# A change to a kernel

A Trainium2 kernel in Tile. Each change is traced through the code before it is run; then its result is given, and at the end why.

## The inputs

From the reference program:

~~~python
D_MODEL = 1024
BATCH = 1
SEQ = 512
DEPTH = 2
N_MIXERS = 3
POOL_WINDOWS = (2, 4, 8, 16)
POOL_GROUPS = len(POOL_WINDOWS)
POOL_GROUP_DIM = D_MODEL // POOL_GROUPS
SGU_CHUNK = 128
SGU_WIDTH = D_MODEL
SGU_HEAD_DIM = 128
SGU_HEADS = SGU_WIDTH // SGU_HEAD_DIM
MLA_HEADS = 16
MLA_Q_LORA = 256
MLA_KV_LORA = 128
MLA_NOPE = 128
MLA_ROPE = 64
MLA_V = 128
ROPE_THETA = 10000.0
Q_BLOCK = 128
D_FF = 4 * D_MODEL
RMS_EPS = 1e-6
LN_EPS = 1e-5
MAX_POS_OFFSET = 4096
N_POOL_LAYERS = len(range(0, DEPTH, N_MIXERS))
N_SGU_LAYERS = len(range(1, DEPTH, N_MIXERS))
N_MLA_LAYERS = len(range(2, DEPTH, N_MIXERS))
kernel_name = 'hybrid_pool_sgu_mla_decoder'
~~~

The reference program's inputs, by name, type and shape:

~~~text
x: float32 [1, 512, 1024]
c: float32 [1, 1024]
positions: int32 [1, 512]
ada_w: float32 [2, 1024, 6144]
ada_b: float32 [2, 6144]
norm_mix_g: float32 [2, 1024]
norm_mlp_g: float32 [2, 1024]
pool_w: float32 [1, 4, 256, 256]
pool_scale: float32 [1, 1024]
sgu_w_in: float32 [1, 1024, 2048]
sgu_ln_g: float32 [1, 1024]
sgu_ln_b: float32 [1, 1024]
sgu_w_s: float32 [1, 8, 128, 128]
sgu_b_s: float32 [1, 8, 128]
sgu_w_out: float32 [1, 1024, 1024]
mla_w_dq_dkv: float32 [0, 1024, 448]
mla_q_norm_g: float32 [0, 256]
mla_kv_norm_g: float32 [0, 128]
mla_w_uq: float32 [0, 256, 3072]
mla_w_ukv: float32 [0, 128, 4096]
mla_w_o: float32 [0, 2048, 1024]
mlp_w1: float32 [2, 1024, 4096]
mlp_w2: float32 [2, 4096, 1024]
final_g: float32 [1024]
~~~

## The kernel

This version passes the check below.

~~~python
from contextlib import ExitStack
import concourse.bass as bass
import concourse.tile as tile
from concourse import mybir
from concourse._compat import with_exitstack
F32 = mybir.dt.float32
F32R = mybir.dt.float32r
AF = mybir.ActivationFunctionType
ALU = mybir.AluOpType
PSUM = bass.MemoryType.PSUM
P = 128
D = 1024
S = 512
KD = D // P
FF = 4096
HEADS = 8
RMS_EPS = 1e-6
LN_EPS = 1e-5
V_C, V_ADAB, V_MIX, V_MLP, V_PS, V_FG, V_N = 0, 8, 104, 120, 136, 144, 152
AHEAD = 2
ADA_PE = 3
@with_exitstack
def decoder_kernel(ctx: ExitStack, tc: tile.TileContext, xT, vecs, ada, pool_w, w1, w2, w_v, w_u, w_o, wsT, lnp, bs, out):
    nc = tc.nc
    V, A, G, T = nc.vector, nc.scalar, nc.gpsimd, nc.tensor
    cp = ctx.enter_context(tc.tile_pool(name="cp", bufs=1))
    raws = ctx.enter_context(tc.tile_pool(name="raws", bufs=6))
    wts = ctx.enter_context(tc.tile_pool(name="wts", bufs=2))
    xs = ctx.enter_context(tc.tile_pool(name="xs", bufs=8))
    hs = ctx.enter_context(tc.tile_pool(name="hs", bufs=8))
    gs = ctx.enter_context(tc.tile_pool(name="gs", bufs=10))
    fs = ctx.enter_context(tc.tile_pool(name="fs", bufs=10))
    sm = ctx.enter_context(tc.tile_pool(name="sm", bufs=2))
    ps = ctx.enter_context(tc.tile_pool(name="ps", bufs=6, space=PSUM))
    ps2 = ctx.enter_context(tc.tile_pool(name="ps2", bufs=1, space=PSUM))
    def f32(t):
        return t.bitcast(F32)
    vec = cp.tile([P, V_N], F32, name="vec")
    nc.sync.dma_start(vec, vecs)
    ones = cp.tile([P, P], F32, name="ones")
    V.memset(ones, 1.0)
    ident = cp.tile([P, P], F32, name="ident")
    G.memset(ident, 0.0)
    G.affine_select(out=ident, in_=ident, compare_op=ALU.not_equal, fill=1.0, base=0, pattern=[[-1, P]], channel_multiplier=1)
    edge = cp.tile([P, 16], F32, name="edge")
    for t in range(16):
        G.memset(edge[:, t : t + 1], 1.0 / (t + 1))
    ca = cp.tile([P, KD], F32, name="ca")
    A.activation(ca, vec[:, V_C : V_C + KD], AF.Silu)
    mods = [cp.tile([P, 48], F32, name=f"mods{i}") for i in range(2)]
    scl = [[cp.tile([P, KD], F32, name=f"scl{i}{n}") for n in range(2)] for i in range(2)]
    x = []
    for k in range(KD):
        xk = xs.tile([P, S], F32, name=f"x{k}", tag="x")
        x.append(xk)
    for k in range(KD):
        nc.sync.dma_start(x[k], xT[:, k, :])
    def load(src, shape=(8, 256)):
        r = raws.tile([P, shape[0], shape[1]], F32, name="raw", tag="raw")
        nc.sync.dma_start(r, src)
        return r
    def split(r, shape=(8, 256)):
        h = wts.tile([P, shape[0], shape[1]], F32R, name="wh", tag="wh")
        l = wts.tile([P, shape[0], shape[1]], F32R, name="wl", tag="wl")
        A.activation(h, r, AF.Copy)
        V.tensor_tensor(l, r, f32(h), ALU.subtract)
        return h, l
    class Block:
        def __init__(self, src, shape=(8, 256)):
            self.src, self.shape, self.raw, self.hl = src, shape, None, None
        def fetch(self):
            if self.raw is None:
                self.raw = load(self.src, self.shape)
        def get(self):
            if self.hl is None:
                self.fetch()
                self.hl = split(self.raw, self.shape)
            return self.hl
    def ada_group(i, cg, npe):
        r = [load(ada[i, cg, :, 4 * h : 4 * h + 4, :], (4, 512)) for h in range(2)]
        w = lambda k: r[k // 4][:, k % 4, :]
        pm = ps2.tile([P, 4], F32, name="pm", tag="pm")
        acc = sm.tile([P, 512], F32, name="acc", tag="acc")
        for k in range(npe, KD):
            if k == npe:
                V.tensor_scalar(acc, w(k), ca[:, k : k + 1], None, ALU.mult)
            else:
                V.scalar_tensor_tensor(acc, w(k), ca[:, k : k + 1], acc, ALU.mult, ALU.add)
        for j in range(4):
            c = slice(P * j, P * j + P)
            for k in range(npe):
                T.matmul(pm[:, j : j + 1], w(k)[:, c], ca[:, k : k + 1], start=(k == 0), stop=False)
            T.matmul(pm[:, j : j + 1], acc[:, c], ones[:, 0:1], start=(npe == 0), stop=True)
        V.tensor_tensor(mods[i][:, 4 * cg : 4 * cg + 4], pm, vec[:, V_ADAB + 48 * i + 4 * cg : V_ADAB + 48 * i + 4 * cg + 4], ALU.add)
        sec = cg // 2
        if cg % 2 == 1 and sec in (1, 4):
            n = sec // 4
            g0 = (V_MIX, V_MLP)[n] + 8 * i
            V.scalar_tensor_tensor(scl[i][n], mods[i][:, 8 * sec : 8 * sec + 8], 1.0, vec[:, g0 : g0 + 8], ALU.add, ALU.mult)
    def mod(i, sec, k):
        return mods[i][:, 8 * sec + k : 8 * sec + k + 1]
    def rms_bcast():
        acc = fs.tile([P, S], F32, name="ssacc", tag="f")
        for k in range(KD):
            if k == 0:
                A.activation(acc, x[k], AF.Square)
            else:
                sq = fs.tile([P, S], F32, name="sq", tag="f")
                A.activation(sq, x[k], AF.Square)
                V.tensor_tensor(acc, acc, sq, ALU.add)
        pss = ps2.tile([P, 4], F32, name="pss", tag="pm")
        for t in range(4):
            T.matmul(pss[:, t : t + 1], acc[:, P * t : P * t + P], ones[:, 0:1], start=True, stop=True)
        r = rsqrt(pss, 1.0 / D, RMS_EPS, 4)
        diag = fs.tile([P, 4, P], F32, name="diag", tag="f")
        V.tensor_tensor(
            diag, ident.unsqueeze(1).to_broadcast([P, 4, P]), r.unsqueeze(2).to_broadcast([P, 4, P]), ALU.mult
        )
        pr = ps2.tile([P, S], F32, name="pr", tag="pr")
        T.matmul(pr, ones, diag.rearrange("p a b -> p (a b)"), start=True, stop=True)
        return pr
    def rsqrt(src, mul, eps, n):
        v = sm.tile([P, n], F32, name="rv", tag=f"rv{n}")
        V.tensor_scalar(v, src, mul, eps, ALU.mult, ALU.add)
        q = sm.tile([P, n], F32, name="rq", tag=f"rq{n}")
        A.activation(q, v, AF.Sqrt)
        r = sm.tile([P, n], F32, name="rr", tag=f"rr{n}")
        V.reciprocal(r, q)
        t = sm.tile([P, n], F32, name="rt", tag=f"rt{n}")
        V.tensor_tensor(t, v, r, ALU.mult)
        V.tensor_tensor(t, t, r, ALU.mult)
        V.tensor_scalar(t, t, -0.5, 1.5, ALU.mult, ALU.add)
        V.tensor_tensor(r, r, t, ALU.mult)
        return r
    def split_act(src, k, bias, pool, tag):
        h = pool.tile([P, S], F32R, name=tag + "h", tag=tag + "h")
        l = pool.tile([P, S], F32R, name=tag + "l", tag=tag + "l")
        if bias is None:
            A.activation(h, src, AF.Copy)
            V.tensor_tensor(l, src, f32(h), ALU.subtract)
        else:
            A.activation(h, src, AF.Identity, bias=bias)
            V.scalar_tensor_tensor(l, src, bias, f32(h), ALU.add, ALU.subtract)
        return h, l
    def norm_split(i, n):
        pr = rms_bcast()
        h = []
        for k in range(KD):
            t = fs.tile([P, S], F32, name="ht", tag="f")
            V.scalar_tensor_tensor(t, x[k], scl[i][n][:, k : k + 1], pr, ALU.mult, ALU.mult)
            h.append(split_act(t, k, mod(i, 3 * n, k), hs, "h"))
        return h
    def mm3(o, w, m, first, last):
        (wh, wl), (mh, ml) = w, m
        T.matmul(o, wl, mh, start=first, stop=False)
        T.matmul(o, wh, ml, start=False, stop=False)
        T.matmul(o, wh, mh, start=False, stop=last)
    def cut(hl, k, c):
        return hl[0][:, k, c], hl[1][:, k, c]
    def residual(k, po, gain):
        V.scalar_tensor_tensor(x[k], po, gain, x[k], ALU.mult, ALU.add)
    for cg in (2, 3, 0, 1):
        ada_group(0, cg, ADA_PE)
    pw = Block(pool_w, (8, 256))
    pw.fetch()
    ada_group(0, 4, ADA_PE)
    ada_group(0, 5, ADA_PE)
    pr = rms_bcast()
    gps = cp.tile([P, KD], F32, name="gps")
    V.tensor_tensor(gps, mods[0][:, 16:24], vec[:, V_PS : V_PS + 8], ALU.mult)
    pwh = pw.get()
    for g in range(4):
        win = 2 << g
        pooled = []
        for ct in range(2):
            k = 2 * g + ct
            t = fs.tile([P, S], F32, name="pt", tag="f")
            V.scalar_tensor_tensor(t, x[k], scl[0][0][:, k : k + 1], pr, ALU.mult, ALU.mult)
            h = fs.tile([P, S], F32, name="ph", tag="f")
            A.activation(h, t, AF.Identity, bias=mod(0, 0, k))
            cur, w = h, 1
            while w < win:
                nx = fs.tile([P, S], F32, name="pn", tag="f")
                V.tensor_tensor(nx[:, w:], cur[:, w:], cur[:, : S - w], ALU.add)
                V.tensor_copy(nx[:, :w], cur[:, :w])
                cur, w = nx, 2 * w
            pd = fs.tile([P, S], F32, name="pd", tag="f")
            V.scalar_tensor_tensor(pd, cur, 1.0 / win, h, ALU.mult, ALU.subtract)
            e = win - 1
            V.tensor_tensor(pd[:, :e], cur[:, :e], edge[:, :e], ALU.mult)
            V.tensor_tensor(pd[:, :e], pd[:, :e], h[:, :e], ALU.subtract)
            pooled.append(split_act(pd, k, None, hs, "h"))
        for m in range(2):
            po = ps.tile([P, S], F32, name="po", tag="mm")
            for ct in range(2):
                mm3(po, cut(pwh, 2 * g + ct, slice(P * m, P * m + P)), pooled[ct], ct == 0, ct == 1)
            residual(2 * g + m, po, gps[:, 2 * g + m : 2 * g + m + 1])
    for cg in (8, 9, 6, 7):
        ada_group(0, cg, ADA_PE)
    def mlp(i, extra):
        seq = [("1", b) for b in range(5)]
        for j in range(4):
            seq += [("2", 4 * j + b) for b in range(4)]
            seq += [("1", b) for b in range(4 * j + 5, min(4 * j + 9, 16))]
        blocks = {}
        for kind, b in seq:
            blocks[kind, b] = Block((w1 if kind == "1" else w2)[i, b])
        extra = list(extra)
        per = -(-len(extra) // (len(seq) - 4)) if extra else 0
        at = 0
        h = norm_split(i, 1)
        g = {}
        def prep(n):
            for q in seq[n : n + AHEAD]:
                blocks[q].get()
        n = 0
        for kind, b in seq:
            prep(n)
            n += 1
            hl = blocks[kind, b].get()
            if kind == "1":
                for s in range(2):
                    f = 2 * b + s
                    po = ps.tile([P, S], F32, name="po", tag="mm")
                    for k in range(KD):
                        mm3(po, cut(hl, k, slice(P * s, P * s + P)), h[k], k == 0, k == KD - 1)
                    r = fs.tile([P, S], F32, name="r", tag="f")
                    A.activation(r, po, AF.Relu)
                    q = fs.tile([P, S], F32, name="q", tag="f")
                    G.tensor_tensor(q, r, r, ALU.mult)
                    g[f] = split_act(q, f, None, gs, "g")
            else:
                j, dp = divmod(b, 4)
                for s in range(2):
                    d = 2 * dp + s
                    po = ps.tile([P, S], F32, name="po", tag="mm")
                    for k in range(KD):
                        mm3(po, cut(hl, k, slice(P * s, P * s + P)), g[8 * j + k], k == 0, k == KD - 1)
                    residual(d, po, mod(i, 5, d))
            for _ in range(per):
                if at < len(extra):
                    extra[at]()
                    at += 1
        while at < len(extra):
            extra[at]()
            at += 1
    ex = [lambda cg=cg: ada_group(0, cg, 0) for cg in (10, 11)]
    ex += [lambda cg=cg: ada_group(1, cg, 0) for cg in (2, 3, 0, 1, 4, 5, 8, 9, 6, 7, 10, 11)]
    mlp(0, ex)
    h = norm_split(1, 0)
    lnt = load(lnp.rearrange("(o a b) -> o a b", o=1, a=2).to_broadcast([P, 2, D]), (2, 1024))
    wb = raws.tile([P, 2, HEADS, P], F32, name="wsbs", tag="raw")
    nc.sync.dma_start(wb[:, 0], wsT)
    nc.sync.dma_start(wb[:, 1], bs.rearrange("(o a b) -> o a b", o=1, a=HEADS).to_broadcast([P, HEADS, P]))
    vt = {}
    for ch in range(2):
        vb = [Block(w_v[ch, kh], (4, 512)) for kh in range(2)]
        po = [ps.tile([P, S], F32, name="po", tag="mm") for _ in range(4)]
        for k in range(KD):
            wh, wl = vb[k // 4].get()
            wk = wh[:, k % 4, :], wl[:, k % 4, :]
            for t in range(4):
                c = slice(P * t, P * t + P)
                mm3(po[t], (h[k][0][:, c], h[k][1][:, c]), wk, k == 0, k == KD - 1)
        for t in range(4):
            v = fs.tile([P, S], F32, name="v", tag="f")
            A.activation(v, po[t], AF.Gelu)
            vt[t, ch] = v
    vn = {}
    for t in range(4):
        st = sm.tile([P, 2, V.BN_STATS_DIM], F32, name="st", tag="st")
        for ch in range(2):
            V.bn_stats(st[:, ch, :], vt[t, ch])
        ag = sm.tile([P, V.BN_AGGR_DIM], F32, name="ag", tag="ag")
        V.bn_aggr(ag, st)
        r = rsqrt(ag[:, 1:2], 1.0, LN_EPS, 1)
        for ch in range(2):
            v = vt[t, ch]
            V.tensor_scalar(v, v, ag[:, 0:1], r, ALU.subtract, ALU.mult)
            V.tensor_tensor(v, v, lnt[:, 0, S * ch : S * ch + S], ALU.mult)
            V.tensor_tensor(v, v, lnt[:, 1, S * ch : S * ch + S], ALU.add)
            vn[t, ch] = split_act(v, 0, None, gs, "g")
    u = []
    ub = [Block(w_u[b]) for b in range(4)]
    for b in range(4):
        for q in ub[b : b + AHEAD]:
            q.get()
        for s in range(2):
            po = ps.tile([P, S], F32, name="po", tag="mm")
            for k in range(KD):
                mm3(po, cut(ub[b].get(), k, slice(P * s, P * s + P)), h[k], k == 0, k == KD - 1)
            t = fs.tile([P, S], F32, name="u", tag="f")
            A.activation(t, po, AF.Gelu)
            u.append(t)
    G.affine_select(
        out=wb[:, 0], in_=wb[:, 0], compare_op=ALU.is_ge, fill=0.0, base=0, pattern=[[0, HEADS], [1, P]], channel_multiplier=-1
    )
    wsh = wts.tile([P, HEADS, P], F32R, name="wsh", tag="wh")
    wsl = wts.tile([P, HEADS, P], F32R, name="wsl", tag="wl")
    A.activation(wsh, wb[:, 0], AF.Copy)
    V.tensor_tensor(wsl, wb[:, 0], f32(wsh), ALU.subtract)
    gt = []
    for hd in range(HEADS):
        po = ps.tile([P, S], F32, name="po", tag="mm")
        ch, c0 = hd // 4, P * (hd % 4)
        for t in range(4):
            vh, vl = vn[t, ch]
            mm3(
                po[:, P * t : P * t + P],
                (vh[:, c0 : c0 + P], vl[:, c0 : c0 + P]),
                (wsh[:, hd, :], wsl[:, hd, :]),
                True,
                True,
            )
        V.tensor_tensor(
            po.rearrange("p (a b) -> p a b", a=4), po.rearrange("p (a b) -> p a b", a=4),
            wb[:, 1, hd, :].unsqueeze(1).to_broadcast([P, 4, P]), ALU.add,
        )
        V.tensor_tensor(u[hd], po, u[hd], ALU.mult)
        gt.append(split_act(u[hd], hd, None, hs, "h"))
    ob = [Block(w_o[b]) for b in range(4)]
    for b in range(4):
        for q in ob[b : b + AHEAD]:
            q.get()
        for s in range(2):
            po = ps.tile([P, S], F32, name="po", tag="mm")
            for k in range(KD):
                mm3(po, cut(ob[b].get(), k, slice(P * s, P * s + P)), gt[k], k == 0, k == KD - 1)
            residual(2 * b + s, po, mod(1, 2, 2 * b + s))
    mlp(1, [])
    pr = rms_bcast()
    for k in range(KD):
        o = fs.tile([P, S], F32, name="o", tag="f")
        V.scalar_tensor_tensor(o, x[k], vec[:, V_FG + k : V_FG + k + 1], pr, ALU.mult, ALU.mult)
        nc.sync.dma_start(out[:, k, :], o)
def _lay_out(inp):
    import numpy as np
    def f(name):
        return np.asarray(inp[name], dtype=np.float32)
    def cols(v):
        return v.reshape(-1, P).T
    def tiles(w, kt, ct):
        return w.reshape(kt, P, -1, ct).transpose(2, 1, 0, 3)
    d = {}
    d["xT"] = f("x")[0].T.reshape(KD, P, S).transpose(1, 0, 2)
    d["vecs"] = np.concatenate(
        [cols(f(n)) for n in ("c", "ada_b", "norm_mix_g", "norm_mlp_g", "pool_scale", "final_g")], axis=1
    )
    d["ada"] = np.stack([tiles(w, KD, 512) for w in f("ada_w")])
    d["pool_w"] = f("pool_w")[0].reshape(8, P, 256).transpose(1, 0, 2)
    d["w1"] = np.stack([tiles(w, KD, 256) for w in f("mlp_w1")])
    d["w2"] = np.stack([w.reshape(4, KD, P, 4, 256).transpose(0, 3, 2, 1, 4).reshape(16, P, KD, 256) for w in f("mlp_w2")])
    win = f("sgu_w_in")[0]
    d["w_v"] = win[:, D:].reshape(2, 4, P, 2, 512).transpose(3, 0, 2, 1, 4)
    d["w_u"] = tiles(win[:, :D], KD, 256)
    d["w_o"] = tiles(f("sgu_w_out")[0], KD, 256)
    d["wsT"] = f("sgu_w_s")[0].transpose(2, 0, 1)
    d["lnp"] = np.concatenate([f("sgu_ln_g")[0], f("sgu_ln_b")[0]])
    d["bs"] = f("sgu_b_s")[0].reshape(-1)
    return {k: np.ascontiguousarray(v) for k, v in d.items()}
def kernel(**inputs):
    import concourse.bacc as _bacc
    from concourse.bass_utils import run_bass_kernel_spmd as _run
    nc = _bacc.Bacc("TRN2", target_bir_lowering=False, num_devices=1)
    arrays, args = {}, []
    for name, a in _lay_out(inputs).items():
        arrays[f"in_{name}"] = a
        args.append(nc.dram_tensor(f"in_{name}", a.shape, mybir.dt.from_np(a.dtype), kind="ExternalInput").ap())
    args.append(nc.dram_tensor("out_0", (P, KD, S), F32, kind="ExternalOutput").ap())
    with tile.TileContext(nc) as tc:
        decoder_kernel(tc, *args)
    r = _run(nc, [arrays], core_ids=[0])
    o = r.results[0]["out_0"]
    return o.transpose(2, 1, 0).reshape(1, S, D)
~~~

## The check

Each version is built for the chip and then run in the instruction-level simulator with its race detector on. The run must end, and the outputs must be finite and agree with the reference within bounds. A version can fail by a data race, a semaphore race, a deadlock, NaN or inf, wrong values, a read of memory that it has not written, or a refusal by the build. The simulator fills memory that was never written with NaN and refuses most reads of bytes that still belong to an earlier tile. Tile gives a tile its slot at its first write; tiles of one tag take their slots in the order in which the code first writes them, while other ready work may be reordered; a deadlock over slots is found when the kernel is built.

## Change 1, to the kernel above

~~~diff
--- before.py
+++ after.py
@@ -12,260 +12,346 @@
 D = 1024
 S = 512
 KD = D // P
-FF = 4096
 HEADS = 8
 RMS_EPS = 1e-6
 LN_EPS = 1e-5
+FULL = ((0, S),)
+HALVES = ((0, S // 2), (S // 2, S))
 V_C, V_ADAB, V_MIX, V_MLP, V_PS, V_FG, V_N = 0, 8, 104, 120, 136, 144, 152
+NB_ADA = 24
+def c_sc(n, k):
+    return 24 * n + 2 * k
+def c_sh(n, k):
+    return 24 * n + 2 * k + 1
+def c_g(n, k):
+    return 24 * n + 16 + k
 AHEAD = 2
-ADA_PE = 3
+N_DVE = 4
 @with_exitstack
-def decoder_kernel(ctx: ExitStack, tc: tile.TileContext, xT, vecs, ada, pool_w, w1, w2, w_v, w_u, w_o, wsT, lnp, bs, out):
+def decoder_kernel(ctx: ExitStack, tc: tile.TileContext, xT, vecs, crow, ada0, ada1, pool_w, w1, w2, w_v, w_u, w_o, wsT, lnp, bs, out):
     nc = tc.nc
     V, A, G, T = nc.vector, nc.scalar, nc.gpsimd, nc.tensor
     cp = ctx.enter_context(tc.tile_pool(name="cp", bufs=1))
-    raws = ctx.enter_context(tc.tile_pool(name="raws", bufs=6))
-    wts = ctx.enter_context(tc.tile_pool(name="wts", bufs=2))
+    raws = ctx.enter_context(tc.tile_pool(name="raws", bufs=5))
+    wts = ctx.enter_context(tc.tile_pool(name="wts", bufs=3))
     xs = ctx.enter_context(tc.tile_pool(name="xs", bufs=8))
     hs = ctx.enter_context(tc.tile_pool(name="hs", bufs=8))
     gs = ctx.enter_context(tc.tile_pool(name="gs", bufs=10))
-    fs = ctx.enter_context(tc.tile_pool(name="fs", bufs=10))
+    fs = ctx.enter_context(tc.tile_pool(name="fs", bufs=9))
     sm = ctx.enter_context(tc.tile_pool(name="sm", bufs=2))
     ps = ctx.enter_context(tc.tile_pool(name="ps", bufs=6, space=PSUM))
-    ps2 = ctx.enter_context(tc.tile_pool(name="ps2", bufs=1, space=PSUM))
+    ps2 = ctx.enter_context(tc.tile_pool(name="ps2", bufs=2, space=PSUM))
     def f32(t):
         return t.bitcast(F32)
+    def ftile(name):
+        return fs.tile([P, S], F32, name=name, tag="f")
+    def bank(name):
+        return ps.tile([P, S], F32, name=name, tag="mm")
+    def bank2(name):
+        return ps2.tile([P, S], F32, name=name, tag="pr")
     vec = cp.tile([P, V_N], F32, name="vec")
     nc.sync.dma_start(vec, vecs)
+    x = [xs.tile([P, S], F32, name=f"x{k}", tag="x") for k in range(KD)]
+    for k in range(KD):
+        nc.sync.dma_start(x[k], xT[:, k, :])
     ones = cp.tile([P, P], F32, name="ones")
     V.memset(ones, 1.0)
     ident = cp.tile([P, P], F32, name="ident")
     G.memset(ident, 0.0)
     G.affine_select(out=ident, in_=ident, compare_op=ALU.not_equal, fill=1.0, base=0, pattern=[[-1, P]], channel_multiplier=1)
+    mhalf = cp.tile([P, 4], F32, name="mhalf")
+    G.memset(mhalf, -0.5)
     edge = cp.tile([P, 16], F32, name="edge")
     for t in range(16):
         G.memset(edge[:, t : t + 1], 1.0 / (t + 1))
+    rows = [cp.tile([P, 256], F32, name=f"row{n}") for n in range(2)]
+    for r in rows:
+        G.memset(r, 0.0)
     ca = cp.tile([P, KD], F32, name="ca")
     A.activation(ca, vec[:, V_C : V_C + KD], AF.Silu)
     mods = [cp.tile([P, 48], F32, name=f"mods{i}") for i in range(2)]
     scl = [[cp.tile([P, KD], F32, name=f"scl{i}{n}") for n in range(2)] for i in range(2)]
-    x = []
-    for k in range(KD):
-        xk = xs.tile([P, S], F32, name=f"x{k}", tag="x")
-        x.append(xk)
-    for k in range(KD):
-        nc.sync.dma_start(x[k], xT[:, k, :])
-    def load(src, shape=(8, 256)):
-        r = raws.tile([P, shape[0], shape[1]], F32, name="raw", tag="raw")
+    def mod(i, c):
+        return mods[i][:, c : c + 1]
+    def load(src, a, b):
+        r = raws.tile([P, a, b], F32, name="raw", tag="raw")
         nc.sync.dma_start(r, src)
         return r
-    def split(r, shape=(8, 256)):
-        h = wts.tile([P, shape[0], shape[1]], F32R, name="wh", tag="wh")
-        l = wts.tile([P, shape[0], shape[1]], F32R, name="wl", tag="wl")
-        A.activation(h, r, AF.Copy)
-        V.tensor_tensor(l, r, f32(h), ALU.subtract)
-        return h, l
     class Block:
-        def __init__(self, src, shape=(8, 256)):
-            self.src, self.shape, self.raw, self.hl = src, shape, None, None
+        def __init__(self, src, a=8, b=256):
+            self.src, self.a, self.b, self.raw, self.hl = src, a, b, None, None
         def fetch(self):
             if self.raw is None:
-                self.raw = load(self.src, self.shape)
+                self.raw = load(self.src, self.a, self.b)
         def get(self):
             if self.hl is None:
                 self.fetch()
-                self.hl = split(self.raw, self.shape)
+                a, b, r = self.a, self.b, self.raw
+                h = wts.tile([P, a, b], F32R, name="wh", tag="wh")
+                l = wts.tile([P, a, b], F32R, name="wl", tag="wl")
+                step = -(-a // 2)
+                for q in range(0, a, step):
+                    c = slice(q, min(q + step, a))
+                    A.activation(h[:, c], r[:, c], AF.Copy)
+                    V.tensor_tensor(l[:, c], r[:, c], f32(h)[:, c], ALU.subtract)
+                self.hl = h, l
             return self.hl
-    def ada_group(i, cg, npe):
-        r = [load(ada[i, cg, :, 4 * h : 4 * h + 4, :], (4, 512)) for h in range(2)]
-        w = lambda k: r[k // 4][:, k % 4, :]
-        pm = ps2.tile([P, 4], F32, name="pm", tag="pm")
-        acc = sm.tile([P, 512], F32, name="acc", tag="acc")
-        for k in range(npe, KD):
-            if k == npe:
-                V.tensor_scalar(acc, w(k), ca[:, k : k + 1], None, ALU.mult)
+    def finish_mods(i, b, pm):
+        V.tensor_tensor(mods[i][:, 2 * b : 2 * b + 2], pm, vec[:, V_ADAB + 48 * i + 2 * b : V_ADAB + 48 * i + 2 * b + 2], ALU.add)
+        n, q = divmod(b, 12)
+        if q < 8:
+            g0 = (V_MIX, V_MLP)[n] + 8 * i + q
+            V.scalar_tensor_tensor(scl[i][n][:, q : q + 1], mod(i, 2 * b), 1.0, vec[:, g0 : g0 + 1], ALU.add, ALU.mult)
+    def ada_pe(b):
+        r = load(ada0[b], KD, 256)
+        acc = sm.tile([P, 256], F32, name="acc", tag="acc")
+        for k in range(N_DVE):
+            if k == 0:
+                V.tensor_scalar(acc, r[:, k], ca[:, k : k + 1], None, ALU.mult)
             else:
-                V.scalar_tensor_tensor(acc, w(k), ca[:, k : k + 1], acc, ALU.mult, ALU.add)
-        for j in range(4):
-            c = slice(P * j, P * j + P)
-            for k in range(npe):
-                T.matmul(pm[:, j : j + 1], w(k)[:, c], ca[:, k : k + 1], start=(k == 0), stop=False)
-            T.matmul(pm[:, j : j + 1], acc[:, c], ones[:, 0:1], start=(npe == 0), stop=True)
-        V.tensor_tensor(mods[i][:, 4 * cg : 4 * cg + 4], pm, vec[:, V_ADAB + 48 * i + 4 * cg : V_ADAB + 48 * i + 4 * cg + 4], ALU.add)
-        sec = cg // 2
-        if cg % 2 == 1 and sec in (1, 4):
-            n = sec // 4
-            g0 = (V_MIX, V_MLP)[n] + 8 * i
-            V.scalar_tensor_tensor(scl[i][n], mods[i][:, 8 * sec : 8 * sec + 8], 1.0, vec[:, g0 : g0 + 8], ALU.add, ALU.mult)
-    def mod(i, sec, k):
-        return mods[i][:, 8 * sec + k : 8 * sec + k + 1]
-    def rms_bcast():
-        acc = fs.tile([P, S], F32, name="ssacc", tag="f")
-        for k in range(KD):
-            if k == 0:
-                A.activation(acc, x[k], AF.Square)
-            else:
-                sq = fs.tile([P, S], F32, name="sq", tag="f")
-                A.activation(sq, x[k], AF.Square)
-                V.tensor_tensor(acc, acc, sq, ALU.add)
-        pss = ps2.tile([P, 4], F32, name="pss", tag="pm")
-        for t in range(4):
-            T.matmul(pss[:, t : t + 1], acc[:, P * t : P * t + P], ones[:, 0:1], start=True, stop=True)
-        r = rsqrt(pss, 1.0 / D, RMS_EPS, 4)
-        diag = fs.tile([P, 4, P], F32, name="diag", tag="f")
-        V.tensor_tensor(
-            diag, ident.unsqueeze(1).to_broadcast([P, 4, P]), r.unsqueeze(2).to_broadcast([P, 4, P]), ALU.mult
-        )
-        pr = ps2.tile([P, S], F32, name="pr", tag="pr")
-        T.matmul(pr, ones, diag.rearrange("p a b -> p (a b)"), start=True, stop=True)
-        return pr
+                V.scalar_tensor_tensor(acc, r[:, k], ca[:, k : k + 1], acc, ALU.mult, ALU.add)
+        pr = bank("prow")
+        for k in range(N_DVE, KD):
+            T.matmul(pr[0:1, 0:256], ca[:, k : k + 1], r[:, k], start=(k == N_DVE), stop=False)
+        T.matmul(pr[0:1, 0:256], ones[:, 0:1], acc, start=(N_DVE == KD), stop=True)
+        row = rows[b % 2]
+        A.activation(row[0:1, :], pr[0:1, 0:256], AF.Copy)
+        pm = bank("pm")
+        for j in range(2):
+            T.matmul(pm[:, j : j + 1], row[:, P * j : P * j + P], ones[:, 0:1], start=True, stop=True)
+        finish_mods(0, b, pm[:, 0:2])
+    cb = cp.tile([P, D], F32, name="cb")
+    def ada_dve(i, src, b):
+        r = load(src, 2, D)
+        pm = sm.tile([P, 2], F32, name="pmv", tag="pmv")
+        for j in range(2):
+            V.scalar_tensor_tensor(r[:, j], r[:, j], 1.0, cb, ALU.mult, ALU.mult, accum_out=pm[:, j : j + 1])
+        finish_mods(i, b, pm)
+    class Norm:
+        def __init__(self):
+            self.acc = ftile("ssacc")
+            self.new = {}
+        def add(self, k, lo, hi, eng=None):
+            if lo not in self.new:
+                self.new[lo] = 1
+                A.activation(self.acc[:, lo:hi], x[k][:, lo:hi], AF.Square)
+                return
+            sq = ftile("sq")
+            A.activation(sq[:, lo:hi], x[k][:, lo:hi], AF.Square)
+            (eng or V).tensor_tensor(self.acc[:, lo:hi], self.acc[:, lo:hi], sq[:, lo:hi], ALU.add)
+        def bcast(self, lo, hi):
+            n = (hi - lo) // P
+            pss = bank2("pss")
+            for t in range(n):
+                T.matmul(pss[:, t : t + 1], self.acc[:, lo + P * t : lo + P * t + P], ones[:, 0:1], start=True, stop=True)
+            r = rsqrt(pss[:, 0:n], 1.0 / D, RMS_EPS, n)
+            diag = ftile("diag")
+            V.tensor_tensor(
+                diag[:, lo:hi].rearrange("p (a b) -> p a b", a=n),
+                ident.unsqueeze(1).to_broadcast([P, n, P]),
+                r.unsqueeze(2).to_broadcast([P, n, P]),
+                ALU.mult,
+            )
+            pr = bank2("prb")
+            T.matmul(pr[:, lo:hi], ones, diag[:, lo:hi], start=True, stop=True)
+            return pr
     def rsqrt(src, mul, eps, n):
         v = sm.tile([P, n], F32, name="rv", tag=f"rv{n}")
         V.tensor_scalar(v, src, mul, eps, ALU.mult, ALU.add)
-        q = sm.tile([P, n], F32, name="rq", tag=f"rq{n}")
-        A.activation(q, v, AF.Sqrt)
         r = sm.tile([P, n], F32, name="rr", tag=f"rr{n}")
-        V.reciprocal(r, q)
+        G.tensor_tensor(r, v, mhalf[:, 0:n], ALU.pow)
         t = sm.tile([P, n], F32, name="rt", tag=f"rt{n}")
         V.tensor_tensor(t, v, r, ALU.mult)
         V.tensor_tensor(t, t, r, ALU.mult)
         V.tensor_scalar(t, t, -0.5, 1.5, ALU.mult, ALU.add)
         V.tensor_tensor(r, r, t, ALU.mult)
         return r
-    def split_act(src, k, bias, pool, tag):
-        h = pool.tile([P, S], F32R, name=tag + "h", tag=tag + "h")
-        l = pool.tile([P, S], F32R, name=tag + "l", tag=tag + "l")
-        if bias is None:
-            A.activation(h, src, AF.Copy)
-            V.tensor_tensor(l, src, f32(h), ALU.subtract)
-        else:
-            A.activation(h, src, AF.Identity, bias=bias)
-            V.scalar_tensor_tensor(l, src, bias, f32(h), ALU.add, ALU.subtract)
-        return h, l
-    def norm_split(i, n):
-        pr = rms_bcast()
-        h = []
-        for k in range(KD):
-            t = fs.tile([P, S], F32, name="ht", tag="f")
-            V.scalar_tensor_tensor(t, x[k], scl[i][n][:, k : k + 1], pr, ALU.mult, ALU.mult)
-            h.append(split_act(t, k, mod(i, 3 * n, k), hs, "h"))
-        return h
+    def pair(pool, tag):
+        return tuple(pool.tile([P, S], F32R, name=tag + q, tag=tag + q) for q in "hl")
+    def norm_tile(i, n, k, pr, hl, lo, hi):
+        h, l = hl
+        c = slice(lo, hi)
+        t = ftile("ht")
+        V.scalar_tensor_tensor(t[:, c], x[k][:, c], scl[i][n][:, k : k + 1], pr[:, c], ALU.mult, ALU.mult)
+        A.activation(h[:, c], t[:, c], AF.Identity, bias=mod(i, c_sh(n, k)))
+        V.scalar_tensor_tensor(l[:, c], t[:, c], mod(i, c_sh(n, k)), f32(h)[:, c], ALU.add, ALU.subtract)
+    def split_act(src, hl):
+        h, l = hl
+        A.activation(h, src, AF.Copy)
+        V.tensor_tensor(l, src, f32(h), ALU.subtract)
+        return hl
     def mm3(o, w, m, first, last):
         (wh, wl), (mh, ml) = w, m
         T.matmul(o, wl, mh, start=first, stop=False)
         T.matmul(o, wh, ml, start=False, stop=False)
         T.matmul(o, wh, mh, start=False, stop=last)
-    def cut(hl, k, c):
-        return hl[0][:, k, c], hl[1][:, k, c]
-    def residual(k, po, gain):
-        V.scalar_tensor_tensor(x[k], po, gain, x[k], ALU.mult, ALU.add)
-    for cg in (2, 3, 0, 1):
-        ada_group(0, cg, ADA_PE)
-    pw = Block(pool_w, (8, 256))
+    def cut(hl, *ix):
+        return hl[0][ix], hl[1][ix]
+    def residual(k, po, gain, lo=0, hi=S):
+        V.scalar_tensor_tensor(x[k][:, lo:hi], po[:, lo:hi], gain, x[k][:, lo:hi], ALU.mult, ALU.add)
+    ALL = slice(None)
+    def wcol(hl, k, s):
+        return cut(hl, ALL, k, slice(P * s, P * s + P))
+    def tok(hl, lo, hi):
+        return cut(hl, ALL, slice(lo, hi))
+    nrm = Norm()
+    for k in range(KD):
+        nrm.add(k, 0, S)
+    pr = nrm.bcast(0, S)
+    pw = Block(pool_w)
+    gps = cp.tile([P, KD], F32, name="gps")
+    b0 = cp.tile([P, KD], F32, name="b0")
+    q = []
+    for k in range(KD):
+        win = 2 << (k // 2)
+        xr = ftile("xr")
+        V.tensor_tensor(xr, x[k], pr, ALU.mult)
+        cur, w = xr, 1
+        while w < win:
+            nx = ftile("pn")
+            V.tensor_tensor(nx[:, w:], cur[:, w:], cur[:, : S - w], ALU.add)
+            A.activation(nx[:, :w], cur[:, :w], AF.Copy)
+            cur, w = nx, 2 * w
+        qk = gs.tile([P, S], F32, name="q", tag="gh")
+        V.scalar_tensor_tensor(qk, cur, 1.0 / win, xr, ALU.mult, ALU.subtract)
+        e = win - 1
+        V.tensor_tensor(qk[:, :e], cur[:, :e], edge[:, :e], ALU.mult)
+        V.tensor_tensor(qk[:, :e], qk[:, :e], xr[:, :e], ALU.subtract)
+        q.append(qk)
+    for b in range(4):
+        ada_pe(b)
     pw.fetch()
-    ada_group(0, 4, ADA_PE)
-    ada_group(0, 5, ADA_PE)
-    pr = rms_bcast()
-    gps = cp.tile([P, KD], F32, name="gps")
-    V.tensor_tensor(gps, mods[0][:, 16:24], vec[:, V_PS : V_PS + 8], ALU.mult)
+    for b in range(4, 12):
+        ada_pe(b)
     pwh = pw.get()
+    pooled = []
+    for k in range(KD):
+        win = 2 << (k // 2)
+        sh = mod(0, c_sh(0, k))
+        V.tensor_scalar(b0[:, k : k + 1], sh, float(win), 1.0 / win, ALU.mult, ALU.mult)
+        V.tensor_tensor(b0[:, k : k + 1], b0[:, k : k + 1], sh, ALU.subtract)
+        pd = ftile("pd")
+        A.activation(pd, q[k], AF.Identity, bias=b0[:, k : k + 1], scale=scl[0][0][:, k : k + 1])
+        pooled.append(split_act(pd, pair(hs, "h")))
+    V.tensor_tensor(gps, mods[0][:, c_g(0, 0) : c_g(0, 0) + 8], vec[:, V_PS : V_PS + 8], ALU.mult)
+    nrm = Norm()
     for g in range(4):
-        win = 2 << g
-        pooled = []
-        for ct in range(2):
-            k = 2 * g + ct
-            t = fs.tile([P, S], F32, name="pt", tag="f")
-            V.scalar_tensor_tensor(t, x[k], scl[0][0][:, k : k + 1], pr, ALU.mult, ALU.mult)
-            h = fs.tile([P, S], F32, name="ph", tag="f")
-            A.activation(h, t, AF.Identity, bias=mod(0, 0, k))
-            cur, w = h, 1
-            while w < win:
-                nx = fs.tile([P, S], F32, name="pn", tag="f")
-                V.tensor_tensor(nx[:, w:], cur[:, w:], cur[:, : S - w], ALU.add)
-                V.tensor_copy(nx[:, :w], cur[:, :w])
-                cur, w = nx, 2 * w
-            pd = fs.tile([P, S], F32, name="pd", tag="f")
-            V.scalar_tensor_tensor(pd, cur, 1.0 / win, h, ALU.mult, ALU.subtract)
-            e = win - 1
-            V.tensor_tensor(pd[:, :e], cur[:, :e], edge[:, :e], ALU.mult)
-            V.tensor_tensor(pd[:, :e], pd[:, :e], h[:, :e], ALU.subtract)
-            pooled.append(split_act(pd, k, None, hs, "h"))
         for m in range(2):
-            po = ps.tile([P, S], F32, name="po", tag="mm")
+            d = 2 * g + m
+            po = bank("po")
             for ct in range(2):
-                mm3(po, cut(pwh, 2 * g + ct, slice(P * m, P * m + P)), pooled[ct], ct == 0, ct == 1)
-            residual(2 * g + m, po, gps[:, 2 * g + m : 2 * g + m + 1])
-    for cg in (8, 9, 6, 7):
-        ada_group(0, cg, ADA_PE)
-    def mlp(i, extra):
-        seq = [("1", b) for b in range(5)]
+                mm3(po, wcol(pwh, 2 * g + ct, m), pooled[2 * g + ct], ct == 0, ct == 1)
+            residual(d, po, gps[:, d : d + 1])
+            nrm.add(d, 0, S)
+    def mlp(i, start, extra, final):
+        g = {}
+        def evac(f, po):
+            r = ftile("r")
+            A.activation(r, po, AF.Relu)
+            q = ftile("q")
+            A.activation(q, r, AF.Square)
+            h, l = pair(gs, "g")
+            A.activation(h, r, AF.Square)
+            V.tensor_tensor(l, q, f32(h), ALU.subtract)
+            g[f] = h, l
+        done, h = start(evac)
+        seq = [("1", b) for b in range(done, 5)]
         for j in range(4):
             seq += [("2", 4 * j + b) for b in range(4)]
             seq += [("1", b) for b in range(4 * j + 5, min(4 * j + 9, 16))]
-        blocks = {}
-        for kind, b in seq:
-            blocks[kind, b] = Block((w1 if kind == "1" else w2)[i, b])
+        blocks = {(kd, b): Block((w1 if kd == "1" else w2)[i, b]) for kd, b in seq}
         extra = list(extra)
-        per = -(-len(extra) // (len(seq) - 4)) if extra else 0
+        due = len(extra) / (len(seq) - 6)
         at = 0
-        h = norm_split(i, 1)
-        g = {}
-        def prep(n):
-            for q in seq[n : n + AHEAD]:
-                blocks[q].get()
-        n = 0
-        for kind, b in seq:
-            prep(n)
-            n += 1
-            hl = blocks[kind, b].get()
+        def m2(j, d, po, lo, hi):
+            hl = blocks["2", 4 * j + d // 2].get()
+            for k in range(KD):
+                mm3(po[:, lo:hi], wcol(hl, k, d % 2), tok(g[8 * j + k], lo, hi), k == 0, k == KD - 1)
+            residual(d, po, mod(i, c_g(1, d)), lo, hi)
+        for n, (kind, b) in enumerate(seq):
+            for qb in seq[n : n + 1 + AHEAD]:
+                blocks[qb].get()
+            while at < len(extra) and at < due * n:
+                extra[at]()
+                at += 1
             if kind == "1":
                 for s in range(2):
-                    f = 2 * b + s
-                    po = ps.tile([P, S], F32, name="po", tag="mm")
+                    po = bank("po")
+                    hl = blocks[kind, b].get()
                     for k in range(KD):
-                        mm3(po, cut(hl, k, slice(P * s, P * s + P)), h[k], k == 0, k == KD - 1)
-                    r = fs.tile([P, S], F32, name="r", tag="f")
-                    A.activation(r, po, AF.Relu)
-                    q = fs.tile([P, S], F32, name="q", tag="f")
-                    G.tensor_tensor(q, r, r, ALU.mult)
-                    g[f] = split_act(q, f, None, gs, "g")
-            else:
-                j, dp = divmod(b, 4)
+                        mm3(po, wcol(hl, k, s), h[k], k == 0, k == KD - 1)
+                    evac(2 * b + s, po)
+            elif b < 14:
                 for s in range(2):
-                    d = 2 * dp + s
-                    po = ps.tile([P, S], F32, name="po", tag="mm")
-                    for k in range(KD):
-                        mm3(po, cut(hl, k, slice(P * s, P * s + P)), g[8 * j + k], k == 0, k == KD - 1)
-                    residual(d, po, mod(i, 5, d))
-            for _ in range(per):
-                if at < len(extra):
-                    extra[at]()
-                    at += 1
-        while at < len(extra):
-            extra[at]()
-            at += 1
-    ex = [lambda cg=cg: ada_group(0, cg, 0) for cg in (10, 11)]
-    ex += [lambda cg=cg: ada_group(1, cg, 0) for cg in (2, 3, 0, 1, 4, 5, 8, 9, 6, 7, 10, 11)]
-    mlp(0, ex)
-    h = norm_split(1, 0)
-    lnt = load(lnp.rearrange("(o a b) -> o a b", o=1, a=2).to_broadcast([P, 2, D]), (2, 1024))
+                    d = 2 * (b % 4) + s
+                    m2(b // 4, d, bank("po"), 0, S)
+                    if b >= 12:
+                        for lo, hi in HALVES:
+                            final(d, lo, hi)
+            elif b == 14:
+                pos = {d: bank("po") for d in range(4, 8)}
+                for lo, hi in HALVES:
+                    for d in range(4, 8):
+                        m2(3, d, pos[d], lo, hi)
+                        final(d, lo, hi)
+    def start0(evac):
+        pr = None
+        ab = 12
+        h = [pair(hs, "h") for _ in range(KD)]
+        wk = []
+        w13 = w1[0, 0:3].rearrange("b p k c -> p b (k c)")
+        pos = [bank("po") for _ in range(6)]
+        pr = nrm.bcast(0, S)
+        for k in range(KD):
+            ada_pe(12 + k)
+            if k % 2 == 0:
+                wk.append(Block(w13[:, :, 256 * k : 256 * k + 512], 3, 512))
+            wk[k // 2].get()
+            norm_tile(0, 1, k, pr, h[k], 0, S)
+            hl = wk[k // 2].get()
+            for f in range(6):
+                c0 = 256 * (k % 2) + P * (f % 2)
+                mm3(pos[f], cut(hl, ALL, f // 2, slice(c0, c0 + P)), h[k], k == 0, k == KD - 1)
+        for f in range(6):
+            evac(f, pos[f])
+        return 3, h
+    def cb_load():
+        nc.sync.dma_start(cb, crow.rearrange("(o a) -> o a", o=1).to_broadcast([P, D]))
+        A.activation(cb, cb, AF.Silu)
+    ex = [cb_load]
+    ex += [lambda b=b: ada_dve(0, ada1[0, b - 20], b) for b in range(20, 24)]
+    ex += [lambda b=b: ada_dve(1, ada1[1 + b // 4, b % 4], b) for b in range(24)]
+    nrm = Norm() if False else nrm
+    nrm1 = Norm()
+    mlp(0, start0, ex, nrm1.add)
+    lnt = load(lnp.rearrange("(o a b) -> o a b", o=1, a=2).to_broadcast([P, 2, D]), 2, D)
+    h = [pair(hs, "h") for _ in range(KD)]
+    vt = {}
+    pos = {}
+    for ch in range(2):
+        vb = [Block(w_v[ch, kh], 4, 512) for kh in range(2)]
+        for hf, (lo, hi) in enumerate(HALVES):
+            if ch == 0:
+                pr = nrm1.bcast(lo, hi)
+            ts = (2 * hf, 2 * hf + 1)
+            for t in ts:
+                pos[t] = bank("po")
+            for k in range(KD):
+                if ch == 0:
+                    norm_tile(1, 0, k, pr, h[k], lo, hi)
+                wk = cut(vb[k // 4].get(), ALL, k % 4)
+                for t in ts:
+                    mm3(pos[t], tok(h[k], P * t, P * t + P), wk, k == 0, k == KD - 1)
+            for t in ts:
+                v = ftile("v")
+                A.activation(v, pos[t], AF.Gelu)
+                vt[t, ch] = v
     wb = raws.tile([P, 2, HEADS, P], F32, name="wsbs", tag="raw")
     nc.sync.dma_start(wb[:, 0], wsT)
     nc.sync.dma_start(wb[:, 1], bs.rearrange("(o a b) -> o a b", o=1, a=HEADS).to_broadcast([P, HEADS, P]))
-    vt = {}
-    for ch in range(2):
-        vb = [Block(w_v[ch, kh], (4, 512)) for kh in range(2)]
-        po = [ps.tile([P, S], F32, name="po", tag="mm") for _ in range(4)]
-        for k in range(KD):
-            wh, wl = vb[k // 4].get()
-            wk = wh[:, k % 4, :], wl[:, k % 4, :]
-            for t in range(4):
-                c = slice(P * t, P * t + P)
-                mm3(po[t], (h[k][0][:, c], h[k][1][:, c]), wk, k == 0, k == KD - 1)
-        for t in range(4):
-            v = fs.tile([P, S], F32, name="v", tag="f")
-            A.activation(v, po[t], AF.Gelu)
-            vt[t, ch] = v
+    G.affine_select(
+        out=wb[:, 0], in_=wb[:, 0], compare_op=ALU.is_ge, fill=0.0, base=0, pattern=[[0, HEADS], [1, P]], channel_multiplier=-1
+    )
     vn = {}
     for t in range(4):
         st = sm.tile([P, 2, V.BN_STATS_DIM], F32, name="st", tag="st")
@@ -279,60 +365,81 @@
             V.tensor_scalar(v, v, ag[:, 0:1], r, ALU.subtract, ALU.mult)
             V.tensor_tensor(v, v, lnt[:, 0, S * ch : S * ch + S], ALU.mult)
             V.tensor_tensor(v, v, lnt[:, 1, S * ch : S * ch + S], ALU.add)
-            vn[t, ch] = split_act(v, 0, None, gs, "g")
-    u = []
+            vn[t, ch] = split_act(v, pair(gs, "g"))
+    ws = [split_act(wb[:, 0, 4 * c : 4 * c + 4, :].rearrange("p a b -> p (a b)"), pair(gs, "g")) for c in range(2)]
+    u = {}
+    gt = {}
     ub = [Block(w_u[b]) for b in range(4)]
-    for b in range(4):
-        for q in ub[b : b + AHEAD]:
-            q.get()
-        for s in range(2):
-            po = ps.tile([P, S], F32, name="po", tag="mm")
-            for k in range(KD):
-                mm3(po, cut(ub[b].get(), k, slice(P * s, P * s + P)), h[k], k == 0, k == KD - 1)
-            t = fs.tile([P, S], F32, name="u", tag="f")
-            A.activation(t, po, AF.Gelu)
-            u.append(t)
-    G.affine_select(
-        out=wb[:, 0], in_=wb[:, 0], compare_op=ALU.is_ge, fill=0.0, base=0, pattern=[[0, HEADS], [1, P]], channel_multiplier=-1
-    )
-    wsh = wts.tile([P, HEADS, P], F32R, name="wsh", tag="wh")
-    wsl = wts.tile([P, HEADS, P], F32R, name="wsl", tag="wl")
-    A.activation(wsh, wb[:, 0], AF.Copy)
-    V.tensor_tensor(wsl, wb[:, 0], f32(wsh), ALU.subtract)
-    gt = []
-    for hd in range(HEADS):
-        po = ps.tile([P, S], F32, name="po", tag="mm")
+    def do_u(n):
+        for qb in ub[n // 2 : n // 2 + 1 + AHEAD]:
+            qb.get()
+        po = bank("po")
+        for k in range(KD):
+            mm3(po, wcol(ub[n // 2].get(), k, n % 2), h[k], k == 0, k == KD - 1)
+        u[n] = ftile("u")
+        A.activation(u[n], po, AF.Gelu)
+    def do_mix(hd):
+        po = bank("po")
         ch, c0 = hd // 4, P * (hd % 4)
         for t in range(4):
-            vh, vl = vn[t, ch]
-            mm3(
-                po[:, P * t : P * t + P],
-                (vh[:, c0 : c0 + P], vl[:, c0 : c0 + P]),
-                (wsh[:, hd, :], wsl[:, hd, :]),
-                True,
-                True,
-            )
+            mm3(po[:, P * t : P * t + P], tok(vn[t, ch], c0, c0 + P), tok(ws[ch], c0, c0 + P), True, True)
         V.tensor_tensor(
-            po.rearrange("p (a b) -> p a b", a=4), po.rearrange("p (a b) -> p a b", a=4),
-            wb[:, 1, hd, :].unsqueeze(1).to_broadcast([P, 4, P]), ALU.add,
+            po.rearrange("p (a b) -> p a b", a=4),
+            po.rearrange("p (a b) -> p a b", a=4),
+            wb[:, 1, hd, :].unsqueeze(1).to_broadcast([P, 4, P]),
+            ALU.add,
         )
         V.tensor_tensor(u[hd], po, u[hd], ALU.mult)
-        gt.append(split_act(u[hd], hd, None, hs, "h"))
+    for op in "u0 u1 u2 u3 m0 u4 m1 m2 u5 m3 m4 u6 m5 u7 m6 m7".split():
+        (do_u if op[0] == "u" else do_mix)(int(op[1]))
+    for hd in range(HEADS):
+        gt[hd] = split_act(u[hd], pair(hs, "h"))
+    nrm2 = Norm()
     ob = [Block(w_o[b]) for b in range(4)]
-    for b in range(4):
-        for q in ob[b : b + AHEAD]:
-            q.get()
-        for s in range(2):
-            po = ps.tile([P, S], F32, name="po", tag="mm")
+    def do_o(d, po, lo, hi):
+        for qb in ob[d // 2 : d // 2 + 1 + AHEAD]:
+            qb.get()
+        for k in range(KD):
+            mm3(po[:, lo:hi], wcol(ob[d // 2].get(), k, d % 2), tok(gt[k], lo, hi), k == 0, k == KD - 1)
+        residual(d, po, mod(1, c_g(0, d)), lo, hi)
+    for d in range(4):
+        do_o(d, bank("po"), 0, S)
+        for lo, hi in HALVES:
+            nrm2.add(d, lo, hi)
+    po4 = {d: bank("po") for d in range(4, 8)}
+    for lo, hi in HALVES:
+        for d in range(4, 8):
+            do_o(d, po4[d], lo, hi)
+            nrm2.add(d, lo, hi)
+    def start1(evac):
+        h = [pair(hs, "h") for _ in range(KD)]
+        wb = [Block(w1[1, b]) for b in range(2)]
+        pos = [bank("po") for _ in range(4)]
+        for lo, hi in HALVES:
+            pr = nrm2.bcast(lo, hi)
             for k in range(KD):
-                mm3(po, cut(ob[b].get(), k, slice(P * s, P * s + P)), gt[k], k == 0, k == KD - 1)
-            residual(2 * b + s, po, mod(1, 2, 2 * b + s))
-    mlp(1, [])
-    pr = rms_bcast()
-    for k in range(KD):
-        o = fs.tile([P, S], F32, name="o", tag="f")
-        V.scalar_tensor_tensor(o, x[k], vec[:, V_FG + k : V_FG + k + 1], pr, ALU.mult, ALU.mult)
-        nc.sync.dma_start(out[:, k, :], o)
+                norm_tile(1, 1, k, pr, h[k], lo, hi)
+                for f in range(4):
+                    mm3(pos[f][:, lo:hi], wcol(wb[f // 2].get(), k, f % 2), tok(h[k], lo, hi), k == 0, k == KD - 1)
+        for f in range(4):
+            evac(f, pos[f])
+        return 2, h
+    nrm3 = Norm()
+    mlp(1, start1, [], nrm3.add)
+    for lo, hi in HALVES:
+        pr = nrm3.bcast(lo, hi)
+        for k in range(KD):
+            o = ftile("o")
+            V.scalar_tensor_tensor(o[:, lo:hi], x[k][:, lo:hi], vec[:, V_FG + k : V_FG + k + 1], pr[:, lo:hi], ALU.mult, ALU.mult)
+            nc.sync.dma_start(out[:, k, lo:hi], o[:, lo:hi])
+def _ada_columns():
+    tiles = []
+    for n in range(2):
+        sh, sc, g = (8 * (3 * n + m) for m in range(3))
+        for k in range(KD):
+            tiles += [sc + k, sh + k]
+        tiles += [g + k for k in range(KD)]
+    return tiles
 def _lay_out(inp):
     import numpy as np
     def f(name):
@@ -341,12 +448,18 @@
         return v.reshape(-1, P).T
     def tiles(w, kt, ct):
         return w.reshape(kt, P, -1, ct).transpose(2, 1, 0, 3)
+    order = _ada_columns()
     d = {}
     d["xT"] = f("x")[0].T.reshape(KD, P, S).transpose(1, 0, 2)
+    adab = f("ada_b").reshape(2, 48, P)[:, order]
     d["vecs"] = np.concatenate(
-        [cols(f(n)) for n in ("c", "ada_b", "norm_mix_g", "norm_mlp_g", "pool_scale", "final_g")], axis=1
+        [cols(v) for v in (f("c"), adab, f("norm_mix_g"), f("norm_mlp_g"), f("pool_scale"), f("final_g"))], axis=1
     )
-    d["ada"] = np.stack([tiles(w, KD, 512) for w in f("ada_w")])
+    d["crow"] = f("c")[0]
+    aw = f("ada_w").reshape(2, D, 48, P)[:, :, order]
+    d["ada0"] = aw[0, :, :40].reshape(KD, P, 20, 256).transpose(2, 1, 0, 3)
+    rest = np.concatenate([aw[0, :, 40:], aw[1]], axis=1)
+    d["ada1"] = rest.reshape(D, 7, 4, 2, P).transpose(1, 2, 4, 3, 0)
     d["pool_w"] = f("pool_w")[0].reshape(8, P, 256).transpose(1, 0, 2)
     d["w1"] = np.stack([tiles(w, KD, 256) for w in f("mlp_w1")])
     d["w2"] = np.stack([w.reshape(4, KD, P, 4, 256).transpose(0, 3, 2, 1, 4).reshape(16, P, KD, 256) for w in f("mlp_w2")])
~~~

### Trace

1. Inventory, in diff order.
 - Constants: `FF` and `ADA_PE` go; `HALVES`, `c_sc/c_sh/c_g` and `N_DVE = 4` arrive. `mods` columns are reordered.
 - Pools: raws 6→5, wts 2→3, fs 10→9. ps2 has bufs 1→2 with a single tag `pr`. `ps` keeps 6 slots, tag `mm`.
 - cp gains `mhalf`, `rows`, `cb`, `b0`; x loads move earlier.
 - `Block.get` splits in two parts.
 - `ada_group` becomes `ada_pe` (two `mm` banks each) and `ada_dve` (no PSUM).
 - `rms_bcast` becomes `Norm`; `rsqrt` uses GpSimd `pow`.
 - The pool stage works on `q` tiles in tag `gh`, and modulates later.
 - `mlp` takes `start`, `extra`, `final`; `start0` holds six banks over a k loop; `start1` holds four.
 - SGU: `w_v` in token halves, `ws` moved to gs, u and mix interleaved, o in halves; output in halves.
 - `_lay_out`: `crow`, `ada0`, `ada1`, reordered `ada_b`.

2. Column order. `_ada_columns` gives sc+k, sh+k for k 0..7, then gates: 24 tiles per n. `finish_mods` for b writes columns 2b and 2b+1. With b=13, divmod gives n=1, q=1, and 2b=26 equals `c_sc(1, 1)`. b=8 starts at column 16, equal to `c_g(0, 0)`. sh, sc and g are sections 3n, 3n+1 and 3n+2, as in the old `mod(0, 0, k)` and sec 1 uses. Consistent.

3. Weight arrays. `ada0` is 40 tiles as 20 blocks of [P, 8, 256]; `load(ada0[b], KD, 256)` matches for b 0..19. `ada1` is 8+48=56 tiles = 7×4×2, shape (7,4,P,2,D). Indices `ada1[0, b - 20]` and `ada1[1 + b // 4, b % 4]` reach at most [6,3]. In bounds.

4. SBUF bytes per partition, with 32-byte padding. cp: 608+512+512+32+64+2048+32+384+128+4096+32+32 = 8480. raws 40960, wts 3×2×8192 = 49152, xs 16384, hs 32768, gs 40960, fs 18432. sm: acc 2048, pmv 64, nine rsqrt tags 576, st 128, ag 64 = 2880. The sum is 210016. The Trainium skill, on the SBUF page, gives about 208 KiB usable. It fits by about 2,800 bytes. PSUM: 6 + 2 = 8 banks, exactly full.

5. `ada_pe` values. `pr[0:1, 0:256]` accumulates k = 4..7 with start at k == 4, then `acc` against `ones` with stop. The flags form one group in one bank. `A.activation(row[0:1, :], ...)` fills row 0; the other partitions come from `G.memset(r, 0.0)`. `row[:, P * j ...]` against `ones[:, 0:1]` puts that row into a column. The two start=True matmuls into `pm` are each complete, so clearing bits loses nothing. ScalarE and VectorE, not GpSimd, read PSUM here, which the PSUM page permits.

6. `rsqrt` reads PSUM on VectorE into `v`; GpSimd then sees only SBUF tiles `v` and `mhalf`. Legal memory. `mhalf` is written in full, 4 columns, and n is at most 4.

7. First norm and pool. `nrm.add` writes acc at k=0. `pr` stays live while eight `xr` are formed; ps2 has two slots, one for `pss`, one for `prb`. fs peak in the widest window is `xr` and two `pn`. Eight `q` tiles fit 10 `gh` slots. The affine after pooling: interior pooled rows of a constant give zero, and only the edge rows need care. The window sum there is cur·1/(t+1), a mean, so a constant shift cancels too. But `b0` is sh·win·(1/win) − sh, about zero. Hence shift has no effect, consistent with the old arithmetic.

8. The first twelve `ada_pe` calls take `prow` and `pm` in turn from tag `mm`. Nothing else holds `mm` then, so each pair is released after its copy and add. The pool's `po` banks are released by `residual`. No stall so far.

9. `start0`. `pos = [bank("po") for _ in range(6)]`, where `bank` is `ps.tile(... tag="mm")`, and `ps` has `bufs=6`. Inside the loop stands `ada_pe(12 + k)`, whose `pr = bank("prow")` and `pm = bank("pm")` are of the same pool and tag. Can seven tiles of this tag be alive at once?
 - k=0: prow12 and pm12 are written first, read and released. `norm_tile(0, 1, 0, ...)` then feeds `mm3(pos[f], ...)` for f 0..5 with `first` true. These are the first writes of the six `pos`, so all six slots are held.
 - k=1: `ada_pe(13)` writes prow13 next in tag order. It needs a slot. The six `pos` are released only after their last accessor, `evac(f, pos[f])`, which stands after the loop, since `last` is `k == KD - 1`.
 - Could prow13 go ahead of `pos`? First writes of one tag keep code order, so no. Even with slots given at the `tile()` call, `pos` would come first and hold all six.

10. Is the dependency real, or could `pos` finish without prow13? `norm_tile(0, 1, 1, ...)` reads `scl[0][1][:, 1:2]` and `mod(0, c_sh(1, 1))`, column 27. Both are written by `finish_mods(0, 13, pm[:, 0:2])` alone; no earlier b reaches column 26 or 27. The k=1 `mm3` needs `h[1]`, and therefore pm13, and therefore prow13. So `pos` waits on prow13, and prow13 waits on a release of `pos`. The cycle closes at k=1 and repeats up to k=7. `ps2` offers no escape, since `ada_pe` never calls `bank2`.

11. Remaining places, briefly. mlp(0): 29 entries in `seq`, 29 extras, due = 29/23. At n=1 `cb_load` and b=20 are traced, at n=2 b=21, at n=3 b=22, at n=4 b=23, so the gates for d=0..7 at n=2..5 are ready in time. By n=23 all extras are done. `start1` holds four banks with nothing else from `mm` inside, so it has room. For b == 14, four `pos` plus none other fit; the trailing b=15 block is handled there through `blocks["2", 15]`. `do_o` holds four likewise.

12. Operand check on `ada_dve`: `scalar_tensor_tensor(..., accum_out=...)` works on SBUF tiles. Whether its accumulator sums is not shown on the printed lines, and the Trainium skill does not say for this op. `w13[:, :, 256 * k : 256 * k + 512]` for even k covers k and k+1, and `c0` picks the matching half.

13. Weighing. Layout, indices, space and mod timing hold. The accumulator semantics are a minor open point, and would show only at run time. The slot cycle of steps 9 and 10 holds on every schedule: six accumulating banks fill the six `mm` slots while each later k needs another `mm` tile before those banks can end. Such a cycle is found when the kernel is built, before any value is computed. The forecast is a deadlock over PSUM slots in `start0`.

Verdict before the run: it deadlocks (chance of passing: 3 in 100).

### Result

The version deadlocked.

~~~text
DeadlockException: Deadlock detected!
Tile acc_859 (needed by I-860, InstTensorScalarPtr from kernel.py::110) is waiting for a slot of tag 'acc' (without tag= or offset=, a tile's tag is its name) of pool 'sm' (bufs=2); all of that tag's slots are held by acc_769, acc_810.
Tile prow_774 (needed by I-775, InstMatmult from kernel.py::115) is waiting for a slot of tag 'mm' of pool 'ps' (bufs=6); all of that tag's slots are held by po_694, po_695, po_696, po_697, po_698, po_699.
Tile raw_988 (needed by I-989, InstDMACopy from kernel.py::78) is waiting for a slot of tag 'raw' (without tag= or offset=, a tile's tag is its name) of pool 'raws' (bufs=5); all of that tag's slots are held by raw_767, raw_808, raw_857, raw_898, raw_947.
If the tiles on a line above must be live at the same time, raise bufs= for their tag or give some of them another tag.
  line 483, in kernel: with tile.TileContext(nc) as tc:
~~~

## Trying a fix

Step 9 found this: `prow_774`, written by I-775 in `ada_pe(13)`, waits on tag `mm` (bufs=6), held by `po_694` to `po_699`. The `acc` and `raw` lines are queued behind it. `prow` and `pm` need slots outside `mm`; `bank2` supplies them without breaking the interleaving.

~~~diff
--- before.py
+++ after.py
@@ -111,5 +111,5 @@
             else:
                 V.scalar_tensor_tensor(acc, r[:, k], ca[:, k : k + 1], acc, ALU.mult, ALU.add)
-        pr = bank("prow")
+        pr = bank2("prow")
         for k in range(N_DVE, KD):
             T.matmul(pr[0:1, 0:256], ca[:, k : k + 1], r[:, k], start=(k == N_DVE), stop=False)
@@ -117,5 +117,5 @@
         row = rows[b % 2]
         A.activation(row[0:1, :], pr[0:1, 0:256], AF.Copy)
-        pm = bank("pm")
+        pm = bank2("pm")
         for j in range(2):
             T.matmul(pm[:, j : j + 1], row[:, P * j : P * j + P], ones[:, 0:1], start=True, stop=True)
~~~

In `start0` the tile `prb` keeps one `ps2` slot through the loop. `pss` frees the other, and `prow` is copied to `row` before `pm` is first written, so one slot serves both in turn. The six `pos` no longer block them, and PSUM stays at eight banks. The risk left is a fault hidden behind the build: `accum_out` in `ada_dve`, or GpSimd `pow`. Chance of passing: 80 in 100.

The patched version passed the check.

The run confirms that the slot cycle is gone and, in the simulator, not on a chip, that the values hold. The patch cures the fault. While `prb` holds its bank, `prow` and `pm` alternate in one `ps2` slot, so the PSUM uses of successive `ada_pe` calls in the loop cannot overlap; their loads and VectorE sums still can. The two lines were not run apart. Making the `ada_pe(12 + k)` calls before the k loop would also break the cycle, giving up the interleaving.

## Why change 1 failed

The deciding rule has three parts: a tile gets its slot at its first write and the first writes of one tag keep code order, both as the check says, and Tile frees that slot only after the tile's last access. So an accumulating bank stays taken until its evacuation. Before the change the old `ada_group` kept its only PSUM tile, `pm`, in `ps2`, so modulation work asked for no `mm` slot.

On a chip. The build stops while the instructions are being ordered, so no program exists and nothing reaches a chip.

The trace in hindsight. Steps 9 and 10 decided it, and both hold. Step 12 left the accumulator of `ada_dve` open; the patched version keeps those lines, so its pass settles that they give values within the bounds. The trace named no second fault, and the run showed none.

To carry over. When a change keeps several accumulating tiles of one tag open across a loop, count them against `bufs`, then check whether anything later iterations need takes a tile of that same tag before those sums can end.
